# A change to a kernel

A Trainium2 kernel in Tile. Each change is traced through the code before it is run; then its result is given, and at the end why.

## The inputs

From the reference program:

~~~python
D_MODEL = 4096
BATCH = 1
SEQ = 256
DEPTH = 1
MIX_WIDTH = D_MODEL
CONV_WIDTH_CH = MIX_WIDTH // 2
ATTN_HEADS = 16
HEAD_DIM = 128
ATTN_WIDTH = ATTN_HEADS * HEAD_DIM
CONV_KERNEL = 31
DILATED_PATTERNS = ((128, 1), (512, 4), (2048, 16))
ATTN_BLOCK = 128
REL_BUCKETS = 32
REL_MAX_DISTANCE = 1024
NORM_EPS = 1e-6
LN_EPS = 1e-5
NEG_INF = -1e30
IN_SPLITS = (CONV_WIDTH_CH, CONV_WIDTH_CH, CONV_WIDTH_CH,
             ATTN_WIDTH, ATTN_WIDTH, ATTN_WIDTH, ATTN_WIDTH)
IN_WIDTH = sum(IN_SPLITS)
kernel_name = "hybrid_conformer_conv_dilated_window_attn_encoder"
_drawn_inputs = setup_inputs
def setup_inputs(seed: int = 0) -> dict:
    key = jax.random.key(seed)
    ks = jax.random.split(key, 12)
    f32 = jnp.float32
    x = jax.random.normal(ks[0], (BATCH, SEQ, D_MODEL), f32)
    norm_g = 1.0 + 0.02 * jax.random.normal(ks[1], (DEPTH, D_MODEL), f32)
    w_in = jax.random.normal(ks[2], (DEPTH, D_MODEL, IN_WIDTH), f32) * D_MODEL ** -0.5
    q_norm_g = 1.0 + 0.02 * jax.random.normal(ks[3], (DEPTH, HEAD_DIM), f32)
    k_norm_g = 1.0 + 0.02 * jax.random.normal(ks[4], (DEPTH, HEAD_DIM), f32)
    rel_bias = 0.5 * jax.random.normal(ks[5], (REL_BUCKETS, ATTN_HEADS), f32)
    conv_w = jax.random.normal(ks[6], (DEPTH, CONV_KERNEL, CONV_WIDTH_CH), f32) * CONV_KERNEL ** -0.5
    conv_b = 0.02 * jax.random.normal(ks[7], (DEPTH, CONV_WIDTH_CH), f32)
    conv_ln_g = 1.0 + 0.02 * jax.random.normal(ks[8], (DEPTH, CONV_WIDTH_CH), f32)
    conv_ln_b = 0.02 * jax.random.normal(ks[9], (DEPTH, CONV_WIDTH_CH), f32)
    w_out = jax.random.normal(ks[10], (DEPTH, MIX_WIDTH, D_MODEL), f32) * MIX_WIDTH ** -0.5
    return {"x": x, "norm_g": norm_g, "w_in": w_in, "q_norm_g": q_norm_g, "k_norm_g": k_norm_g,
            "rel_bias": rel_bias, "conv_w": conv_w, "conv_b": conv_b, "conv_ln_g": conv_ln_g,
            "conv_ln_b": conv_ln_b, "w_out": w_out}
def setup_inputs(seed=0):
    import zlib
    import numpy as np
    out = dict(_drawn_inputs(seed))
    spreads = {}
    factors = {'norm_g': 7.086,
     'q_norm_g': 8.0,
     'k_norm_g': 8.0,
     'conv_b': 5.978,
     'conv_ln_g': 8.0,
     'conv_ln_b': 8.0}
    for name, (base, spread) in spreads.items():
        noise = np.random.default_rng([zlib.crc32(name.encode()), seed]).standard_normal(out[name].shape)
        drawn = base * np.exp(spread * noise) if base else spread * noise
        out[name] = __import__('jax').numpy.asarray(drawn.astype(out[name].dtype))
    for name, factor in factors.items():
        out[name] = (out[name] * factor).astype(out[name].dtype)
    return out
~~~

## The kernel

This version passes the check below.

~~~python
import math
from collections import deque
from contextlib import ExitStack
import numpy as np
import concourse.bass as bass
import concourse.tile as tile
from concourse import mybir
from concourse._compat import with_exitstack
F32 = mybir.dt.float32
F32R = mybir.dt.float32r
AF = mybir.ActivationFunctionType
ALU = mybir.AluOpType
AX = mybir.AxisListType
P = 128
S = 256
D = 4096
KT = D // P
NH = 16
DH = 128
CW = 2048
TAPS = 31
MID = TAPS // 2
NORM_EPS = 1e-6
LN_EPS = 1e-5
SCALE = DH ** -0.5
NEG = -1e30
RB = 32
NDEL = 2 * S
DVE_STEP, ACT_STEP = 950, 1400
AHEAD = 3
RAW = 3
XN_LOAD = {1 + (5 * c + 1) // 2: c for c in range(8)}
XN_SQUARE = {n + 5 + s: (c, s) for n, c in XN_LOAD.items() for s in range(2)}
EVAC_TABLE = {"conv": AF.Sigmoid, "agv": AF.Silu, "gate": AF.Silu}
C_VAL, C_GLU, C_GATE, C_Q, C_K, C_V, C_AG = (2048 * i for i in range(7))
GROUPS = [("conv", cb, C_GLU + 512 * cb, C_VAL + 512 * cb) for cb in range(4)]
for _hg in range(4):
    GROUPS.append(("agv", _hg, C_AG + 512 * _hg, C_V + 512 * _hg))
    GROUPS.append(("qk", _hg, C_Q + 512 * _hg, C_K + 512 * _hg))
GROUPS += [("gate", gp, C_GATE + 1024 * gp, C_GATE + 1024 * gp + 512) for gp in range(2)]
N_IN = len(GROUPS)
GROUPS += [("out", og, 1024 * og, 1024 * og + 512) for og in range(4)]
FUSED = (0, 1, 2, 3, 4, 5)
OUT_ORDERS = [(8, 9, 10, 0, 6, 1, 11, 2, 7, 3, 12, 4, 13, 5, 14, 15)]
OUT_ORDERS += 3 * [(8, 9, 0, 10, 1, 11, 2, 6, 3, 7, 4, 12, 5, 13, 14, 15)]
W_SLOTS, W_MORE = 8, 2
VECS = {"conv_b": 0, "ln_g": 16, "ln_b": 32, "q_g": 48, "k_g": 49}
def _relative():
    bucket, pattern = np.zeros(NDEL, np.int64), np.zeros(NDEL, np.float32)
    half, exact, dmax = RB // 2, RB // 4, 1024
    for m in range(NDEL):
        d = m - (S - 1)
        n = abs(d)
        if n < exact:
            b = n
        else:
            b = exact + int(
                np.float32(np.log(np.float32(n) / np.float32(exact)))
                / np.float32(math.log(dmax / exact))
                * np.float32(half - exact)
            )
            b = min(b, half - 1)
        b += half if d > 0 else 0
        bucket[m] = b
        c = int(n <= 64) + int(n % 4 == 0 and n <= 256) + int(n % 16 == 0 and n <= 1024)
        pattern[m] = math.log(c) if c else NEG
    return bucket, pattern
class Lane:
    def __init__(self, width):
        self.gens = deque()
        self.width = width
    def add(self, gen):
        self.gens.append(gen)
    def step(self, left):
        spent = 0
        for gen in list(self.gens)[: self.width]:
            if min(left) <= 0:
                break
            try:
                cost = next(gen) or 0
            except StopIteration:
                self.gens.remove(gen)
                continue
            cost = cost if isinstance(cost, tuple) else (cost, 0)
            for i in range(2):
                left[i] -= cost[i]
            spent += sum(cost)
        return spent
@with_exitstack
def layer_kernel(
    ctx: ExitStack,
    tc: tile.TileContext,
    x,
    x_cols,
    w,
    vecs,
    conv_w,
    bias_rows,
    y,
):
    nc = tc.nc
    xs = x[0].rearrange("(s p) d -> p s d", p=P)
    const = ctx.enter_context(tc.tile_pool(name="const", bufs=1))
    sb = ctx.enter_context(tc.tile_pool(name="sb", bufs=1))
    ps = ctx.enter_context(tc.tile_pool(name="ps", bufs=1, space=bass.MemoryType.PSUM))
    def t4(name):
        return sb.tile([P, 4, 256], F32, tag="c4", bufs=15, name=name)
    def t2(name):
        return sb.tile([P, 512], F32, tag="t2", bufs=6, name=name)
    def h2(name):
        return t2(name).rearrange("p (a b) -> p a b", a=2)
    def side(name):
        return ps.tile([P, 512], F32, tag="side", bufs=4, name=name)
    ones = const.tile([P, P], F32, name="ones")
    nc.vector.memset(ones, 1.0 / CW)
    def rsqrt(src, shape, mul, eps, name):
        n = int(np.prod(shape[1:]))
        tag = "rs_small" if n <= 32 else "rs_big"
        v = sb.tile(shape, F32, tag=tag, bufs=6, name=name + "v")
        r = sb.tile(shape, F32, tag=tag, bufs=6, name=name + "r")
        t = sb.tile(shape, F32, tag=tag, bufs=6, name=name + "t")
        cost = 60 + n
        nc.vector.tensor_scalar(v, src, mul, eps, op0=ALU.mult, op1=ALU.add)
        yield cost
        nc.scalar.activation(r, v, AF.Sqrt)
        yield
        nc.vector.reciprocal(r, r)
        nc.vector.tensor_mul(t, r, r)
        yield 3 * cost
        nc.vector.tensor_mul(t, t, v)
        nc.vector.tensor_scalar(t, t, -0.5, 1.5, op0=ALU.mult, op1=ALU.add)
        nc.vector.tensor_mul(r, r, t)
        yield 3 * cost
        return r
    warm = const.tile([P, 1], F32, name="warm")
    first_x = const.tile([P, KT + S], F32, name="first_x")
    g_cols = first_x[:, 0:KT]
    vec_cols = const.tile([P, 50], F32, name="vec_cols")
    def col(nm, i=0):
        return vec_cols[:, VECS[nm] + i : VECS[nm] + i + 1]
    n_pairs = KT // 2
    groups, n_in = GROUPS, N_IN
    NG = len(groups)
    raw_tiles = {}
    def load_pair(j, cuts=(0, 2048), between=None):
        g, jj = divmod(j, n_pairs)
        if g >= NG:
            return
        if groups[g][0] == "out":
            jj = (OUT_ORDERS[g - n_in][jj] + n_pairs // 2) % n_pairs
        rt = sb.tile([P, 2048], F32, tag="raw", bufs=RAW, name=f"raw{j}")
        raw_tiles[j] = rt.rearrange("p (k c) -> p k c", k=2)
        for lo, hi in zip(cuts, cuts[1:]):
            nc.sync.dma_start(rt[:, lo:hi], w[g, jj, :, lo:hi])
            if between and hi == 1024:
                between()
    w_split = {}
    def ws(name):
        return sb.tile([P, 1024], F32R, tag="ws", bufs=W_SLOTS, name=name)
    def split_w(n):
        j, kk = divmod(n, 2)
        src = raw_tiles[j][:, kk]
        wh, wl = ws(f"wh{n}"), ws(f"wl{n}")
        if n:
            nc.scalar.copy(wh, src)
            nc.vector.tensor_sub(wl, src, wh.bitcast(F32))
        else:
            a, b = slice(0, 512), slice(512, 1024)
            nc.vector.tensor_copy(wh[:, a], src[:, a])
            split_x(0)
            nc.scalar.copy(wh[:, b], src[:, b])
            for c in (a, b):
                nc.vector.tensor_sub(wl[:, c], src[:, c], wh[:, c].bitcast(F32))
        w_split[n] = (wh, wl)
        if kk == 1:
            del raw_tiles[j]
            load_pair(j + RAW)
    xh, xl = {}, {}
    def new_split(k, nm):
        h = sb.tile([P, S], F32R, tag="xh", bufs=KT, name=f"{nm}h{k}")
        l = sb.tile([P, S], F32R, tag="xl", bufs=KT, name=f"{nm}l{k}")
        return h, l
    ss = const.tile([P, 2, 8], F32, name="ss")
    xT, x_chunks = {}, {}
    def load_xT(k0, n, queue):
        t = t4(f"xT{k0}")
        queue.dma_start(
            t[:, :n, :].rearrange("p a b -> p (a b)"),
            x_cols[:, KT + S * k0 : KT + S * (k0 + n)],
        )
        for i in range(n):
            xT[k0 + i] = t[:, i, :]
    def load_x(c):
        t = t4(f"x{c}").rearrange("p a b -> p (a b)").rearrange("p (s d) -> p s d", s=2)
        nc.sync.dma_start(t, xs[:, :, 512 * c : 512 * c + 512])
        x_chunks[c] = t
    def square_x(c, s):
        junk = t2(f"junk{c}_{s}")
        nc.scalar.activation(
            junk, x_chunks[c][:, s, :], AF.Square, accum_out=ss[:, s, c : c + 1]
        )
    def split_x(k):
        h, l = new_split(k, "x")
        src = xT.pop(k)
        nc.scalar.activation(h, src, AF.Copy, scale=g_cols[:, k : k + 1])
        nc.vector.scalar_tensor_tensor(
            l, src, g_cols[:, k : k + 1], h.bitcast(F32), op0=ALU.mult, op1=ALU.subtract
        )
        xh[k], xl[k] = h, l
    state = {}
    def finish_rstd():
        tot = const.tile([P, 2], F32, name="sstot")
        nc.vector.reduce_sum(tot, ss, axis=AX.X)
        r = yield from rsqrt(tot, [P, 2], 1.0 / D, NORM_EPS, "rx")
        keep = const.tile([P, 2], F32, name="rstd")
        nc.vector.tensor_copy(keep, r)
        state["rstd"] = [keep[:, s : s + 1] for s in range(2)]
    gqk = const.tile([P, 1], F32, name="gqk")
    wT = const.tile([P, 16, TAPS], F32, name="wT")
    bias_dram = tc.dram_tile([NH, NDEL], F32, name="bias_dram")
    def setup_gen():
        for _ in range(8):
            yield
        nc.sync.dma_start(vec_cols, vecs)
        nc.sync.dma_start(wT.rearrange("p a b -> p (a b)"), conv_w)
        for _ in range(4):
            yield
        nc.vector.tensor_mul(gqk, col("q_g"), col("k_g"))
        yield
        tb = t4("tb").rearrange("p a b -> p (a b)")[0:NH, :]
        nc.sync.dma_start(tb, bias_rows)
        for _ in range(4):
            yield
        nc.vector.tensor_add(tb[:, :NDEL], tb[:, :NDEL], tb[:, NDEL:])
        nc.sync.dma_start(bias_dram, tb[:, :NDEL])
        yield 600
    aT, cT, mixA = {}, {}, {}
    conv_ready = {}
    def backwards(ap):
        *lead, (step, n) = ap.ap
        return bass.AP(
            tensor=ap.tensor, offset=ap.offset + (n - 1) * step, ap=[*lead, [-step, n]]
        )
    def turn(tile_, name, flip=False):
        tmp = t4(name)
        src = tile_.rearrange("p a b -> p (a b)")
        flat = tmp.rearrange("p a b -> p (a b)")
        for s in range(2):
            nc.vector.transpose(flat[:, 512 * s : 512 * s + 512], src[:, 512 * s : 512 * s + 512])
            yield 620
        blocks = flat.rearrange("p (s t b x) -> p s t b x", s=2, t=4, b=4)
        dst = src.rearrange("p (t s a x) -> p s t a x", t=4, s=2, a=4)
        for b in range(4):
            for a in range(4):
                v = blocks[32 * a : 32 * a + 32, :, :, b, :]
                to = 3 - a if flip else a
                nc.scalar.copy(
                    dst[32 * b : 32 * b + 32, :, :, to, :], backwards(v) if flip else v
                )
                if a % 2 == 1:
                    yield 0, 620
    def glu_post(cb, a):
        yield
        yield from turn(a, f"turn_a{cb}")
        aT[cb] = a
        conv_ready[cb] = True
    def conv_gen(cb):
        while cb not in conv_ready:
            yield
        a = aT[cb]
        c = cT[cb] = t4(f"cT{cb}")
        for tp in range(0, 4, 2):
            for t in (tp, tp + 1):
                ch = 4 * cb + t
                nc.vector.tensor_scalar(
                    c[:, t, :], a[:, t, :], wT[:, ch, MID : MID + 1], col("conv_b", ch),
                    op0=ALU.mult, op1=ALU.add,
                )
                yield 335
            for k in range(TAPS):
                sh = k - MID
                if sh == 0:
                    continue
                lo, hi = max(0, -sh), min(S, S - sh)
                for t in (tp, tp + 1):
                    ch = 4 * cb + t
                    nc.vector.scalar_tensor_tensor(
                        c[:, t, lo:hi], a[:, t, lo + sh : hi + sh], wT[:, ch, k : k + 1],
                        c[:, t, lo:hi], op0=ALU.mult, op1=ALU.add,
                    )
                    yield 335
    def bcast4(ap):
        return bass.AP(tensor=ap.tensor, offset=ap.offset, ap=[ap.ap[0], [0, 4], [1, S]])
    def channel_mean(srcs, name):
        tot = sb.tile([P, S], F32, tag="rs_big", bufs=6, name=name + "tot")
        for i, make in enumerate(srcs):
            v = make()
            if i:
                part = sb.tile([P, S], F32, tag="rs_big", bufs=6, name=f"{name}p{i}")
            else:
                part = tot
            nc.vector.reduce_sum(part, v.rearrange("p t s -> p s t"), axis=AX.X)
            yield 1135
            if i:
                nc.vector.tensor_add(tot, tot, part)
                yield 335
        yield
        yield
        pm = side(name + "pm")
        nc.tensor.matmul(pm[:, :S], ones, tot, start=True, stop=True)
        yield
        return pm
    conv_done = {}
    def ln_gen():
        pm = yield from channel_mean([lambda cb=cb: cT[cb] for cb in range(4)], "mu")
        mu = sb.tile([P, S], F32, tag="rs_big", bufs=6, name="mu")
        nc.scalar.copy(mu, pm[:, :S])
        yield
        for cb in range(4):
            nc.vector.tensor_sub(cT[cb], cT[cb], bcast4(mu))
            yield 1135
        def square(cb):
            sq = t4(f"sq{cb}")
            nc.scalar.activation(sq, cT[cb], AF.Square)
            return sq
        pv = yield from channel_mean([lambda cb=cb: square(cb) for cb in range(4)], "va")
        r = yield from rsqrt(pv[:, :S], [P, S], 1.0, LN_EPS, "rc")
        for cb in range(4):
            nc.vector.tensor_mul(cT[cb], cT[cb], bcast4(r))
            yield 1135
        for cb in range(4):
            for t in range(4):
                ch = 4 * cb + t
                nc.scalar.activation(
                    cT[cb][:, t, :], cT[cb][:, t, :], AF.Silu,
                    bias=col("ln_b", ch), scale=col("ln_g", ch),
                )
                if t % 2 == 1:
                    yield 900
            conv_done[cb] = True
    mix_ready = {}
    def gate_post(cb, g):
        yield
        yield from turn(g, f"turn_g{cb}")
        while cb not in conv_done:
            yield
        for t in range(4):
            nc.vector.tensor_mul(cT[cb][:, t, :], cT[cb][:, t, :], g[:, t, :])
            mix_ready[NH + 4 * cb + t] = cT[cb][:, t, :]
            yield 335
    def ag_post(hg, ag):
        yield
        yield from turn(ag, f"turn_ag{hg}")
        mixA[hg] = ag
    vt, qt, kt = {}, {}, {}
    qk_ready = {}
    def qk_norm(hg):
        st = sb.tile([P, 16], F32, tag="rs_small", bufs=6, name=f"ssqk{hg}")
        both = (qt[hg], kt[hg])
        for i, src in enumerate(both):
            sq = t4(f"sq{hg}_{i}")
            nc.scalar.activation(sq, src, AF.Square)
            yield 0, 1000
            yield
            for s in range(2):
                o = 8 * i + 4 * s
                v = sq.rearrange("p a b -> p (a b)")[:, 512 * s : 512 * s + 512]
                nc.vector.reduce_sum(
                    st[:, o : o + 4], v.rearrange("p (h d) -> p h d", h=4), axis=AX.X
                )
                yield 600
        r = yield from rsqrt(st, [P, 16], 1.0 / DH, NORM_EPS, f"rqk{hg}")
        for i, src in enumerate(both):
            for s in range(2):
                v = src.rearrange("p a b -> p (a b)")[:, 512 * s : 512 * s + 512]
                v = v.rearrange("p (h d) -> p h d", h=4)
                a = r[:, 8 * i + 4 * s : 8 * i + 4 * s + 4]
                rb = bass.AP(tensor=a.tensor, offset=a.offset, ap=[a.ap[0], [1, 4], [0, DH]])
                nc.vector.tensor_mul(v, v, rb)
                yield 600
        yield from turn(qt[hg], f"turn_q{hg}", flip=True)
        yield from turn(kt[hg], f"turn_k{hg}")
        yield
        nc.vector.tensor_scalar_mul(kt[hg], kt[hg], gqk)
        yield 650
        qk_ready[hg] = True
    def head_gen(hg, hh):
        h = 4 * hg + hh
        hs = slice(DH * hh, DH * hh + DH)
        while hg not in qk_ready:
            yield
        T = sb.tile([P, 384], F32, tag="toep", bufs=2, name=f"T{h}")
        nc.sync.dma_start(
            T,
            bass.AP(
                tensor=bias_dram.tensor,
                offset=bias_dram.offset + h * NDEL,
                ap=[[1, P], [1, 384]],
            ),
        )
        psc = side(f"psc{h}").rearrange("p (i j) -> p i j", i=2)
        for it in range(2):
            nc.tensor.matmul(
                psc[:, it, :], qt[hg][:, hh, P * it : P * it + P], kt[hg][:, hh, :],
                start=True, stop=True,
            )
        yield
        pr = t2(f"pr{h}")
        pi = pr.rearrange("p (i j) -> p i j", i=2)
        window = bass.AP(tensor=T.tensor, offset=T.offset + P, ap=[T.ap[0], [-P, 2], [1, 256]])
        nc.vector.scalar_tensor_tensor(pi, psc, SCALE, window, op0=ALU.mult, op1=ALU.add)
        nm = sb.tile([P, 2], F32, tag="st", bufs=8, name=f"nm{h}")
        z = sb.tile([P, 2], F32, tag="st", bufs=8, name=f"z{h}")
        nc.vector.reduce_max(nm, pi, axis=AX.X, negate=True)
        yield 1200
        for it in range(2):
            nc.scalar.activation(
                pi[:, it, :], pi[:, it, :], AF.Exp,
                bias=nm[:, it : it + 1], accum_out=z[:, it : it + 1],
            )
        yield 0, 700
        nc.vector.reciprocal(z, z)
        for it in range(2):
            nc.vector.tensor_scalar_mul(pi[:, it, :], pi[:, it, :], z[:, it : it + 1])
        yield 600
        tmp = t2(f"turn_p{h}")
        nc.vector.transpose(tmp, pr)
        yield 620
        blocks = tmp.rearrange("p (i j b x) -> p j i b x", i=2, j=2, b=4)
        dst = pr.rearrange("p (j i a x) -> p j i a x", j=2, i=2, a=4)
        for b in range(4):
            for a in range(4):
                nc.scalar.copy(
                    dst[32 * b : 32 * b + 32, :, :, 3 - a, :],
                    backwards(blocks[32 * a : 32 * a + 32, :, :, b, :]),
                )
            yield 0, 800
        yield
        pT = pr.rearrange("p (j i) -> p j i", j=2)
        po = side(f"po{h}")
        for jt in range(2):
            nc.tensor.matmul(
                po[:, :S], vt[hg][:, jt, hs], pT[:, jt, :], start=jt == 0, stop=jt == 1
            )
        yield
        m = mixA[hg][:, hh, :]
        nc.vector.tensor_mul(m, m, po[:, :S])
        mix_ready[h] = m
        yield 400
    mh, ml = {}, {}
    progress = {"in": -1}
    mx = {}
    def mix_split_gen():
        for i in range(KT):
            j, odd = OUT_ORDERS[0][i // 2], i % 2
            kk = 2 * j + odd
            while not (kk in mix_ready and progress["in"] >= i + 2):
                yield
            if j in FUSED:
                if odd:
                    yield from mix_fuse(j)
                continue
            h, l = new_split(kk, "m")
            src = mix_ready[kk]
            nc.scalar.copy(h, src)
            nc.vector.tensor_sub(l, src, h.bitcast(F32))
            mh[kk], ml[kk] = h, l
            yield 335
    def mix_fuse(j):
        a0, a1 = mix_ready[2 * j], mix_ready[2 * j + 1]
        a11, a21, a12, a22 = a0[:, :P], a0[:, P:], a1[:, :P], a1[:, P:]
        sums = t2(f"mix_sums{j}")
        s1, s2, s3, s4 = (sums[:, P * i : P * i + P] for i in range(4))
        nc.vector.tensor_add(s1, a21, a22)
        nc.vector.tensor_sub(s2, s1, a11)
        yield 400
        nc.vector.tensor_sub(s3, a11, a21)
        nc.vector.tensor_sub(s4, a12, s2)
        yield 400
        b0, b1 = new_split(2 * j, "m"), new_split(2 * j + 1, "m")
        more = sb.tile([P, 2, 512], F32R, tag="c4", bufs=15, name=f"mx{j}")
        parts = [[b[:, :P] for b in b0], [b[:, P:] for b in b0], b1]
        parts.append([more[:, i, : 3 * P] for i in range(2)])
        for (h, l), src in zip(parts, (a11, s1, a1, sums[:, P:])):
            nc.scalar.copy(h, src)
            nc.vector.tensor_sub(l, src, h.bitcast(F32))
            yield 300, 300
        names = {"a11": parts[0], "s1": parts[1]}
        names["a12"] = [b[:, :P] for b in b1]
        names["a22"] = [b[:, P:] for b in b1]
        for i in range(3):
            names[f"s{i + 2}"] = [more[:, hl, P * i : P * i + P] for hl in range(2)]
        mx[j] = names
    fg, gate_lane, mix_lane, conv_lane = Lane(3), Lane(1), Lane(1), Lane(1)
    fg.add(setup_gen())
    for cb in range(4):
        conv_lane.add(conv_gen(cb))
    conv_lane.add(ln_gen())
    mix_lane.add(mix_split_gen())
    left = [0, 0]
    def pump():
        for i, quota in enumerate((DVE_STEP, ACT_STEP)):
            left[i] = min(left[i] + quota, quota)
        for _ in range(3):
            mix_lane.step(left)
        gate_lane.step(left)
        fg.step(left)
        for _ in range(8):
            if not conv_lane.step(left):
                break
    xr_tiles = {}
    def add_out(g, e, s, acc, queues=(nc.sync,)):
        c, n = groups[g][2 + e], 512 // len(queues)
        for i, queue in enumerate(queues):
            t = xr_tiles[(g, e)][:, s, n * i : n * i + n]
            nc.vector.tensor_add(t, t, acc[:, n * i : n * i + n])
            queue.dma_start(y[0][P * s : P * s + P, c + n * i : c + n * i + n], t)
    def evacuate(g, e, accs):
        kind, idx = groups[g][:2]
        rstd = state.get("rstd")
        if kind == "conv" and e == 1:
            pair = state["sig"]
        else:
            tile_ = t4(f"{kind}{idx}_{e}")
            pair = tile_.rearrange("p a b -> p (a b)").rearrange("p (s c) -> p s c", s=2)
        for s in range(2):
            t = pair[:, s, :]
            if kind == "conv" and e == 0:
                nc.scalar.activation(t, accs[s], AF.Sigmoid, scale=rstd[s])
                state["sig"], state["sig_tile"] = pair, tile_
            elif kind == "conv":
                nc.vector.scalar_tensor_tensor(t, accs[s], rstd[s], t, op0=ALU.mult, op1=ALU.mult)
            elif kind == "gate" or (kind == "agv" and e == 0):
                nc.scalar.activation(t, accs[s], AF.Silu, scale=rstd[s])
            elif s == 0:
                nc.vector.tensor_scalar_mul(t, accs[s], rstd[s])
            else:
                nc.scalar.activation(t, accs[s], AF.Copy, scale=rstd[s])
        if kind == "conv" and e == 1:
            fg.add(glu_post(idx, state["sig_tile"]))
        elif kind == "gate":
            gate_lane.add(gate_post(2 * idx + e, tile_))
        elif kind == "agv" and e == 0:
            fg.add(ag_post(idx, tile_))
        elif kind == "agv":
            vt[idx] = pair
        elif kind == "qk" and e == 0:
            qt[idx] = tile_
        elif kind == "qk":
            kt[idx] = tile_
            fg.add(qk_norm(idx))
            for hh in range(4):
                fg.add(head_gen(idx, hh))
    accs = {}
    def products(n, e, part):
        g, k = divmod(n, KT)
        if k == 0 and part == 0:
            accs[(g, e)] = [
                ps.tile([P, 512], F32, tag="acc", bufs=4, name=f"acc{g}_{e}_{s}") for s in range(2)
            ]
        h, l = xh[k], xl[k]
        wp = w_split[n][part][:, 512 * e : 512 * e + 512]
        for s in range(2):
            a = accs[(g, e)][s]
            hs, ls = h[:, P * s : P * s + P], l[:, P * s : P * s + P]
            if part == 0:
                nc.tensor.matmul(a, hs, wp, start=k == 0, stop=False)
                nc.tensor.matmul(a, ls, wp, start=False, stop=False)
            else:
                nc.tensor.matmul(a, hs, wp, start=False, stop=k == KT - 1)
        if part == 1:
            if k == KT - 1:
                evacuate(g, e, accs.pop((g, e)))
            if e == 1:
                del w_split[n]
    class Out:
        def __init__(self):
            self.held = {"ws": 0, "c4": 0}
            self.tags = {}
            self.settled = False
            self.parts = {}
            self.todo = deque()
            for u in range((NG - n_in) * n_pairs):
                og, slot = divmod(u, n_pairs)
                j = OUT_ORDERS[og][slot]
                make = self.split_fused if j in FUSED else self.split_plain
                self.todo.extend((n, f, u) for n, f in make(u))
        def tile(self, name, of):
            tag = "ws" if self.held["ws"] < W_SLOTS else "c4"
            self.held[tag] += 1
            self.tags.setdefault(of, []).append(tag)
            bufs = W_SLOTS if tag == "ws" else 15
            return sb.tile([P, 1024], F32R, tag=tag, bufs=bufs, name=name)
        def free(self, of):
            for tag in self.tags.pop(of):
                self.held[tag] -= 1
        def step(self, most=W_SLOTS):
            if not self.todo or sum(self.held.values()) + self.todo[0][0] > most:
                return False
            _, f, u = self.todo.popleft()
            f()
            if not self.todo or self.todo[0][2] != u:
                j = n_in * n_pairs + u
                del raw_tiles[j]
                load_pair(j + RAW)
            return True
        def split_plain(self, u):
            def part(k):
                src = raw_tiles[n_in * n_pairs + u][:, k]
                h, l = self.tile(f"oh{u}_{k}", (u, k)), self.tile(f"ol{u}_{k}", (u, k))
                nc.scalar.copy(h, src)
                nc.vector.tensor_sub(l, src, h.bitcast(F32))
                self.parts[(u, k)] = (h, l)
            return [(2, lambda k=k: part(k)) for k in range(2)]
        def split_fused(self, u):
            kept = {}
            def halves(name, of):
                return self.tile(f"{name}_{u}", (u, of)).rearrange("p (a c) -> p a c", a=2)
            def both(name, src):
                h, l = halves(f"{name}h", name), halves(f"{name}l", name)
                nc.scalar.copy(h, src)
                return h, l
            def low(h, l, src):
                nc.vector.tensor_sub(l, src, h.bitcast(F32))
            def keep(names, h, l):
                for i, nm in enumerate(names):
                    self.parts[(u, nm)] = (h[:, i, :], l[:, i, :])
            def one():
                r = raw_tiles[n_in * n_pairs + u].rearrange("p k (e c) -> p (k e) c", e=2)
                kept["r"] = r
                t13 = kept["t13"] = t4(f"t13_{u}").rearrange("p a b -> p (a b)").rearrange(
                    "p (a c) -> p a c", a=2
                )
                nc.vector.tensor_sub(t13, r[:, 1:4:2, :], r[:, 0:2, :])
                h, l = both("b", r[:, 0:3:2, :])
                low(h, l, r[:, 0:3:2, :])
                keep(("b11", "b21"), h, l)
            def two():
                r, t13 = kept["r"], kept["t13"]
                t24 = kept["t24"] = t4(f"t24_{u}").rearrange("p a b -> p (a b)").rearrange(
                    "p (a c) -> p a c", a=2
                )
                h, l = both("t13", t13)
                nc.vector.tensor_sub(t24[:, 0, :], r[:, 3, :], t13[:, 0, :])
                low(h, l, t13)
                keep(("t1", "t3"), h, l)
            def three():
                r, t24 = kept["r"], kept["t24"]
                nc.vector.tensor_sub(t24[:, 1, :], r[:, 2, :], t24[:, 0, :])
                hl = halves("b22s", "b22")
                nc.scalar.copy(hl[:, 0, :], r[:, 3, :])
                low(hl[:, 0, :], hl[:, 1, :], r[:, 3, :])
                self.parts[(u, "b22")] = (hl[:, 0, :], hl[:, 1, :])
            def four():
                h, l = both("t24", kept["t24"])
                low(h, l, kept["t24"])
                keep(("t2", "t4"), h, l)
            return [(2, one), (2, two), (1, three), (2, four)]
        def bank(self, og, name, tag):
            return ps.tile([P, 512], F32, tag=tag, bufs=4, name=f"{name}_{og}")
        def triple(self, acc, a, b, start, stop):
            nc.tensor.matmul(acc, a[0], b[0], start=start, stop=False)
            nc.tensor.matmul(acc, a[1], b[0], start=False, stop=False)
            nc.tensor.matmul(acc, a[0], b[1], start=False, stop=stop)
        def before(self):
            while self.step(W_SLOTS + (W_MORE if self.settled else 0)):
                pass
        def run(self):
            for og in range(NG - n_in):
                self.group(og)
        def group(self, og):
            tags = ("acc", "side") if og % 2 == 0 else ("side", "acc")
            g = n_in + og
            one = {n: self.bank(og, n, tags[0]) for n in ("c11", "c21", "c12", "c22")}
            more = None
            fused_left = len(FUSED)
            for slot, j in enumerate(OUT_ORDERS[og]):
                u = og * n_pairs + slot
                self.settled |= slot == 10
                if slot == 9:
                    for e in range(2):
                        c = groups[g][2 + e]
                        t = t4(f"xr{g}_{e}").rearrange("p a b -> p (a b)")
                        t = t.rearrange("p (s c) -> p s c", s=2)
                        nc.sync.dma_start(t, xs[:, :, c : c + 512])
                        xr_tiles[(g, e)] = t
                if j in FUSED:
                    if more is None:
                        import sys as _s
                        while j not in mx or fg.gens:
                            _s.stderr.write(f"PUMP og{og} slot{slot} {j in mx} {len(fg.gens)}\n")
                            pump()
                        more = {n: self.bank(og, n, tags[1]) for n in ("m1", "m5", "m6", "m7")}
                    first, last = fused_left == len(FUSED), fused_left == 1
                    self.fused(u, j, one, more, first, last)
                    fused_left -= 1
                    if last:
                        self.add_more(g, more)
                else:
                    self.plain(g, u, j, one, slot == 0, slot == n_pairs - 1)
        def fused(self, u, j, one, more, first, last):
            while j not in mx:
                pump()
            a = mx[j]
            rows = (
                (more["m1"], "a11", "b11", ""), (one["c11"], "a12", "b21", "b"),
                (more["m5"], "s1", "t1", ""), (more["m7"], "s3", "t3", "t13"),
                (one["c12"], "s4", "b22", "b22"),
                (more["m6"], "s2", "t2", ""), (one["c21"], "a22", "t4", "t24"),
            )
            for i, (acc, an, bn, freed) in enumerate(rows):
                self.before()
                own = acc in more.values()
                self.triple(acc, a[an], self.parts.pop((u, bn)), own and first, own and last)
                if freed:
                    self.free((u, freed))
                if i in (2, 5):
                    pump()
        def plain(self, g, u, j, one, first, last):
            for k in (2 * j, 2 * j + 1):
                while k not in mh:
                    pump()
            if last:
                for e in range(2):
                    for s in range(2):
                        for k in range(2):
                            self.before()
                            self.plain_block(u, j, k, s, e, one, False, k == 1)
                        end = g == NG - 1 and (s, e) == (1, 1)
                        add_out(g, e, s, one[f"c{s + 1}{e + 1}"],
                                (nc.scalar, nc.sync) if end else (nc.sync,))
                for k in range(2):
                    del self.parts[(u, k)]
                    self.free((u, k))
                return
            for k in range(2):
                for e in range(2):
                    self.before()
                    for s in range(2):
                        self.plain_block(u, j, k, s, e, one, first and k == 0, False)
                del self.parts[(u, k)]
                self.free((u, k))
                pump()
        def plain_block(self, u, j, k, s, e, one, start, stop):
            h, l = mh[2 * j + k], ml[2 * j + k]
            a = (h[:, P * s : P * s + P], l[:, P * s : P * s + P])
            b = tuple(t[:, 512 * e : 512 * e + 512] for t in self.parts[(u, k)])
            self.triple(one[f"c{s + 1}{e + 1}"], a, b, start, stop)
        def add_more(self, g, more):
            r = [[xr_tiles[(g, e)][:, s, :] for e in range(2)] for s in range(2)]
            m1, u, v = t2(f"m1s{g}"), t2(f"us{g}"), t2(f"vs{g}")
            nc.scalar.copy(m1, more["m1"])
            nc.vector.tensor_add(r[0][1], r[0][1], more["m5"])
            nc.vector.tensor_add(r[1][1], r[1][1], more["m5"])
            nc.vector.tensor_add(u, m1, more["m6"])
            nc.vector.tensor_add(v, u, more["m7"])
            for dst, src in ((r[0][0], m1), (r[0][1], u), (r[1][0], v), (r[1][1], v)):
                nc.vector.tensor_add(dst, dst, src)
    out = Out()
    nc.scalar.dma_start(first_x, x_cols[:, 0 : KT + S])
    xT[0] = first_x[:, KT:]
    load_pair(0, (0, 512, 1024, 2048), between=lambda: load_xT(1, 1, nc.sync))
    load_xT(2, 2, nc.sync)
    load_pair(1, (0, 1024, 2048))
    load_xT(4, 4, nc.sync)
    load_pair(2)
    load_xT(8, 4, nc.sync)
    nc.scalar.copy(warm, ones[:, 0:1])
    spin = side("spin")
    for _ in range(7):
        nc.tensor.matmul(spin[:, :P], ones, ones, start=True, stop=True)
    split_w(0)
    split_x(1)
    split_w(1)
    for n in range(n_in * KT):
        g, k = divmod(n, KT)
        if g == n_in - 1:
            progress["in"] = k
            import sys as _s
            _s.stderr.write(f"k{k} fg{len(fg.gens)} gl{len(gate_lane.gens)} mh{len(mh)} mx{len(mx)} ready{len(mix_ready)}\n")
        if n == 0:
            for part in range(2):
                for e in range(2):
                    products(n, e, part)
            for m in (2, 3):
                split_x(m)
                split_w(m)
            rstd_steps = finish_rstd()
        else:
            products(n, 0, 0)
            if k == KT - 1:
                products(n, 0, 1)
            if k > 0 and n > 1:
                products(n - 1, 1, 0)
                products(n - 1, 1, 1)
            if n + 3 < KT:
                split_x(n + 3)
            if n + AHEAD < n_in * KT:
                split_w(n + AHEAD)
            else:
                out.step()
            if k < KT - 1:
                products(n, 0, 1)
            else:
                products(n, 1, 0)
                products(n, 1, 1)
        if n % 4 == 0 and 12 + n < KT:
            load_xT(12 + n, 4, nc.sync)
        if n in XN_LOAD:
            load_x(XN_LOAD[n])
        if n in XN_SQUARE:
            square_x(*XN_SQUARE[n])
        if k == KT - 3 and groups[g][0] in EVAC_TABLE:
            nc.scalar.activation(warm, ones[:, 0:1], EVAC_TABLE[groups[g][0]])
        if 26 <= n <= 28:
            next(rstd_steps)
        elif n == 29:
            list(rstd_steps)
        pump()
    progress["in"] = KT + 2
    out.run()
def _layout(i):
    def cols(a):
        return a.reshape(-1, P).T
    w_in, w_out = i["w_in"][0], i["w_out"][0]
    n_pairs = KT // 2
    bucket, pattern = _relative()
    w = np.empty((len(GROUPS), n_pairs, P, 2, 2, 512), np.float32)
    for g, (kind, _, *firsts) in enumerate(GROUPS):
        src = w_out if kind == "out" else w_in
        for e, c in enumerate(firsts):
            part = src[:, c : c + 512].reshape(n_pairs, 2, P, 512)
            w[g, :, :, :, e] = part.transpose(0, 2, 1, 3)
    x_cols = i["x"][0].T.reshape(KT, P, S).transpose(1, 0, 2).reshape(P, KT * S)
    vecs = [i[n][0] for n in ("conv_b", "conv_ln_g", "conv_ln_b", "q_norm_g", "k_norm_g")]
    return {
        "x": i["x"],
        "x_cols": np.concatenate([cols(i["norm_g"][0]), x_cols], axis=1),
        "w": w.reshape(len(GROUPS), n_pairs, P, 2048),
        "vecs": np.concatenate([cols(v) for v in vecs], axis=1),
        "conv_w": i["conv_w"][0].T.reshape(16, P, TAPS).transpose(1, 0, 2).reshape(P, -1),
        "bias_rows": np.concatenate(
            [i["rel_bias"].T[:, bucket], np.tile(pattern, (NH, 1))], axis=1
        ),
    }
_OUT = ((1, S, D), "float32")
def kernel(**inputs):
    import concourse.bacc as _bacc
    from concourse.bass_utils import run_bass_kernel_spmd as _run
    nc = _bacc.Bacc("TRN2", target_bir_lowering=False, num_devices=1)
    arrays, args = {}, []
    feed = _layout({name: np.asarray(a) for name, a in inputs.items()})
    for name, a in feed.items():
        a = np.ascontiguousarray(a)
        arrays[f"in_{name}_dram"] = a
        args.append(
            nc.dram_tensor(
                f"in_{name}_dram", a.shape, mybir.dt.from_np(a.dtype), kind="ExternalInput"
            ).ap()
        )
    args.append(
        nc.dram_tensor(
            "out_dram", _OUT[0], mybir.dt.from_np(np.dtype(_OUT[1])), kind="ExternalOutput"
        ).ap()
    )
    with tile.TileContext(nc) as tc, tc.manual_schedule():
        layer_kernel(tc, *args)
    r = _run(nc, [arrays], core_ids=[0])
    return r.results[0]["out_dram"]
~~~

## The check

Each version is built for the chip and then run in the instruction-level simulator with its race detector on. The run must end, and the outputs must be finite and agree with the reference within bounds. A version can fail by a data race, a semaphore race, a deadlock, NaN or inf, wrong values, a read of memory that it has not written, or a refusal by the build. The simulator fills memory that was never written with NaN and refuses most reads of bytes that still belong to an earlier tile. Tile gives a tile its slot at its first write; tiles of one tag take their slots in the order in which the code first writes them, while other ready work may be reordered; a deadlock over slots is found when the kernel is built.

## Change 1, to the kernel above

~~~diff
--- before.py
+++ after.py
@@ -257,8 +257,7 @@
                 nc.scalar.copy(
                     dst[32 * b : 32 * b + 32, :, :, to, :], backwards(v) if flip else v
                 )
-                if a % 2 == 1:
-                    yield 0, 620
+            yield 0, 1240
     def glu_post(cb, a):
         yield
         yield from turn(a, f"turn_a{cb}")
@@ -451,21 +450,28 @@
     progress = {"in": -1}
     mx = {}
     def mix_split_gen():
-        for i in range(KT):
-            j, odd = OUT_ORDERS[0][i // 2], i % 2
-            kk = 2 * j + odd
-            while not (kk in mix_ready and progress["in"] >= i + 2):
+        waiting, done = list(OUT_ORDERS[0]), 0
+        while waiting:
+            for j in waiting:
+                if 2 * j in mix_ready and 2 * j + 1 in mix_ready:
+                    break
+            else:
                 yield
+                continue
+            while progress["in"] < done + 3:
+                yield
+            waiting.remove(j)
+            done += 2
             if j in FUSED:
-                if odd:
-                    yield from mix_fuse(j)
+                yield from mix_fuse(j)
                 continue
-            h, l = new_split(kk, "m")
-            src = mix_ready[kk]
-            nc.scalar.copy(h, src)
-            nc.vector.tensor_sub(l, src, h.bitcast(F32))
-            mh[kk], ml[kk] = h, l
-            yield 335
+            for kk in (2 * j, 2 * j + 1):
+                h, l = new_split(kk, "m")
+                src = mix_ready[kk]
+                nc.scalar.copy(h, src)
+                nc.vector.tensor_sub(l, src, h.bitcast(F32))
+                mh[kk], ml[kk] = h, l
+                yield 335
     def mix_fuse(j):
         a0, a1 = mix_ready[2 * j], mix_ready[2 * j + 1]
         a11, a21, a12, a22 = a0[:, :P], a0[:, P:], a1[:, :P], a1[:, P:]
@@ -700,6 +706,8 @@
                     self.plain(g, u, j, one, slot == 0, slot == n_pairs - 1)
         def fused(self, u, j, one, more, first, last):
             while j not in mx:
+                import sys as _s
+                _s.stderr.write(f"PUMP u{u} j {j}\n")
                 pump()
             a = mx[j]
             rows = (
@@ -719,6 +727,8 @@
         def plain(self, g, u, j, one, first, last):
             for k in (2 * j, 2 * j + 1):
                 while k not in mh:
+                    import sys as _s
+                    _s.stderr.write(f"PUMP u{u} k {k}\n")
                     pump()
             if last:
                 for e in range(2):
~~~

### Trace

1. Hunks in order.
 - `turn`: `if a % 2 == 1: yield 0, 620` becomes `yield 0, 1240` once per `b`. A turn takes 2+4 steps instead of 2+8. Operands are unchanged; the `c4` temporary is `tmp`.
 - `mix_split_gen`: the fixed walk over `OUT_ORDERS[0]` becomes "first pair in the list whose two halves are ready". It touches tags `xh`, `xl`, `t2` and, through `mix_fuse`, `c4` (15 slots).
 - `fused` and `plain`: a stderr line inside each pump loop. No device effect.

2. `turn` copies. Is any operand moved? All 16 copies are still emitted in the same order after both transposes, between the same tiles. Only pacing alters: one step emits four copies and charges 1240 against the ACT quota of 1400. Values are untouched.

3. Slots of `xh`/`xl`. Could a mix split be written before an x split is dead? The gate is `while progress["in"] < done + 3: yield`. For the first pair, done=0 requires k=3, and the slots of x0 and x1 are needed; at k=3 `products(n - 1, 1, ...)` has been emitted for k=2, so x0 and x1 are past their last use. A middle pair, done=14, requires k=17 and takes x14, x15. The last, done=30, requires 33, and `progress["in"] = KT + 2` gives 34. The old odd element needed i+2 = done+3, the same number. This closes.

4. Consumers. `mx[j]`, `mh[kk]` and `ml[kk]` are keyed by pair, not by order, and `plain`/`fused` pump until the key is present. Every j is removed from `waiting` once. A ready pair is final, because `mix_ready[h]` is set after the multiply into `mixA` and `mix_ready[NH + ...]` after the gate multiply. Values close, as does the Python loop.

5. Which pair is taken first now? The old walk began with j=8 and 9, which need kk 16..19, the four tiles of gate block 0. `progress["in"]` is set only in the last input group, n=416..447. Gate blocks 0 and 1 are evacuated at n=415. `gate_lane` has width 1, so `gate_post(0)` takes at best one step a pump:
 - n=415: the bare `yield`.
 - k=0: first transpose.
 - k=1: second transpose.
 - k=2: the four copies of b=0.
 Three copy groups and four multiplies remain at k=3. So j=8, 9 and 10 are not ready then. j=0 (heads 0, 1) comes from the first qk group, long finished. The new code takes j=0 at k=3, and afterwards 1 and 2, since 6, 7 and 11 are not ready either (step 7 checks heads 12–15).

6. Does the gate lane still advance while fuses run? `pump` steps `mix_lane` three times, before `gate_lane` and `fg`, and `Lane.step` breaks on `min(left) <= 0`. A fuse has steps 400, 400, then four of (300, 300). DVE budget by hand, 950 added per pump and capped:
 - k=3: 950→550→150→−150 (fuse 0: two add steps, first part). Gate and `fg` get nothing.
 - k=4: 800→500→200→−100 (remaining parts; the fourth writes `more`).
 - k=5: 850; `done`=2 needs k=5, which holds: 450, 50, −250 (fuse 1).
 - k=6: 700→400→100→−200 (`more` of fuse 1).
 - k=7: 750; `done`=4 needs 7, which holds: 350, −50 (fuse 2).
 - k=8: 900→600→300→0, and `min(left) <= 0` stops the rest.
 - k=9: 950→650; the fourth part of fuse 2 writes its `more`.
 From k=3 to that write the gate and foreground lanes receive no step. A budget debt entering k=3 would shift this only slightly. `gate_post(0)` is frozen in the middle of `turn`.

7. How many `c4` tiles are live there? First, is head group 3 unfinished? Its qk group ends at n=383. `qk_norm(3)` has 8+4+4+12+2 = 30 steps at one per pump, so `qk_ready[3]` comes near n=412. A head then needs about 12 more steps, and head 15 enters the width-3 lane only after that. At k=3 (n=419) none of heads 12–15 can be complete, so `qt[3]`, `kt[3]`, `vt[3]` and `mixA[3]` are alive. Live tiles at k=3:
 - cT[0..3]: 4, each awaiting the gate multiply and the mix split.
 - mixA[0..3]: 4, none yet split.
 - qt[3], kt[3], vt[3]: 3.
 - gate tiles of blocks 0 and 1: 2.
 - `tmp` of `turn_g0`: 1, with three copy groups outstanding.
 That is 14 of 15. If the convolution were late, its `a` and `sq` tiles would only add to it.

8. Adding the fuses. Fuse 0 writes `mx0`: 15. Fuse 1: its parts a11, s1 and a1 are emitted before the part on `sums[:, P:]`, and they are the last reads of heads 2 and 3, so `mixA[0]` frees before `mx1` is written: still 15. Fuse 2 reads heads 4 and 5 of `mixA[1]`, which stays alive because heads 6 and 7 are unsplit. `nc.scalar.copy(h, src)` into `mx2` therefore needs a sixteenth tile.
 `mx0` and `mx1` cannot free early, since the out groups read them four times.

9. Can something already issued free a slot? Each candidate's last access is emitted after the `mx2` write: the remaining `turn_g0` copies are ACT instructions behind that ACT copy; gate tiles and cT need those copies; qt, kt and vt need later head steps, whose softmax also runs on ACT; `mixA[1]` needs fuse 3, whose split copies are ACT too. The kernel is traced under `tc.manual_schedule()`, and ScalarE is strict FIFO by the Trainium skill's TensorE page. The ACT copy then waits on a slot that only later ACT work releases. Whether the builder could hoist the independent `turn_g0` copies is not shown; the name `manual_schedule` suggests emitted order.

10. Did the old order avoid this? It waited on j=8, so gate 0 finished its turn and multiplies with the lanes unstarved, releasing `tmp` and the gate tile; pairs 8 and 9 released cT[0] before the first fuse. The walk also placed 10, 6, 11 and 7 between fuses. That margin is removed by the diff.

11. Other places. `t2` carries one `sums` per fuse, and frees it at the fourth part; the `side` banks still wait for `fg.gens` to empty. Neither is met earlier.

12. Weighing: values, x-slot gating and keys close. The fault is the early fusing, which claims `c4` tiles while the gate turn and head group 3 are starved, giving sixteen tiles for fifteen slots. The forecast is a slot deadlock reported at build; the remaining doubt is the approximate lane pacing and the scheduler's freedom.

Verdict before the run: it deadlocks (chance of passing: 20 in 100).

### Result

The version deadlocked.

~~~text
DeadlockException: Deadlock detected!
Tile mx2_9179 (needed by I-9202, InstTensorCopy from kernel.py::491) is waiting for a slot of tag 'c4' of pool 'sb' (bufs=15); all of that tag's slots are held by agv1_0_4836, agv2_0_6233, agv3_0_7603, agv3_1_7622, cT0_1018, cT1_1954, cT2_2927, cT3_3872, gate0_0_8941, gate0_1_8960, mx0_9057, mx1_9127, qk3_0_8309, qk3_1_8328, turn_g0_8984.
Tile raw217_9223 (needed by I-9224, InstDMACopy from kernel.py::154) is waiting for a slot of tag 'raw' of pool 'sb' (bufs=3); all of that tag's slots are held by raw214_9074, raw215_9119, raw216_9171.
If the tiles on a line above must be live at the same time, raise bufs= for their tag or give some of them another tag.
  line 876, in kernel: with tile.TileContext(nc) as tc, tc.manual_schedule():
~~~

## Trying a fix

Steps 5 to 9 of the trace found it: `mx2_9179` is the sixteenth `c4` tile, and the fifteen holders include `mx0_9057`, `mx1_9127`, the unfinished `turn_g0_8984` and `qk3_0_8309`. The repair has to hold fuses back until plain pairs have released tiles, without restoring the fixed walk.

~~~diff
--- before.py
+++ after.py
@@ -454,4 +454,6 @@
         while waiting:
             for j in waiting:
+                if j in FUSED and len(mh) < 2 * len(mx) + 6:
+                    continue
                 if 2 * j in mix_ready and 2 * j + 1 in mix_ready:
                     break
~~~

Fuse f now waits for f + 3 plain pairs, the margin of the old order, while plain pairs go in any ready order. After pairs 8, 9 and 6 and fuse 0, `c4` holds at most 13, and the last two gate tiles make 15. The consumer needs no more plain pairs than it has already taken, so no pump loop sticks. A tight `t2` count remains: three heads in step hold six tiles, and a fuse's `sums` would be a seventh. Chance of passing: 83 in 100.

The patched version passed the check.

The pass bears out that fuses claimed `c4` tiles too early; the patched version was not run on a chip. The run does not measure the counts of 13 and 15 tiles or show how near `t2` comes to a seventh tile. The patch cures the fault for the check: plain pairs still go first-ready. It gives up the early fuses, even fuses 0 and 1, whose tiles still found slots in the failing build.

## Why change 1 failed

The case turns on a first write that waits for a free slot when all that would free one is emitted behind it. ScalarE is a strict FIFO by the Trainium skill's page "TensorE: Matmul & The Clock Gate". Before the change, the walk put three plain pairs ahead of the first fuse and one more ahead of each later fuse, so gate and head tiles were released first.

On a chip. The build stops while the instructions are being ordered, so no program exists and nothing reaches a chip.

The trace in hindsight. Step 8 decided it, on the budget of step 6 and the count of 14 in step 7; agv0_0 is absent from the listed holders because `mixA[0]` had been freed. Step 5 is false in "The new code takes j=0 at k=3": j is chosen by the `for` before `while progress["in"] < done + 3`, so long before k=3; only the fuse starts there. Step 10 is false in "placed 10, 6, 11 and 7 between fuses": 10 precedes fuse 0, so 6, 11, 7, and later 12 and 13, lie between. Step 8 slips in a detail: the s1 part reads `sums`, so only the a11 and a1 parts are the last reads of heads 2 and 3. Step 9 left open whether the builder could hoist the remaining `turn_g0` copies; the message settles that it did not. The patched version keeps the order of steps in `pump` and bounds the fuses instead.

To carry over. When a fixed order of consumers becomes first-ready, recount the live tiles of a shared tag at each new first write, and check which lanes the earlier work starves in a budgeted `pump`.
